# Starting the first layer's input projection inside the norm phase: earlier weight splits on the scalar and GpSimd engines, and the first two projection tiles moved ahead of the attention pipeline

A Trainium2 kernel in raw Bass, reviewed for correctness before it was run.

## The reference

~~~python
import math
import jax, jax.numpy as jnp
from jax import lax
import numpy as np
D_MODEL = 1024
BATCH = 1
SEQ = 1024
DEPTH = 2
N_A_LAYERS = DEPTH // 2
N_B_LAYERS = DEPTH - N_A_LAYERS
A_HEADS = 8
A_HEAD_DIM = 64
A_INNER = A_HEADS * 2 * A_HEAD_DIM
B_HEADS = 16
B_KV_HEADS = 2
B_HEAD_DIM = 64
B_GROUP = B_HEADS // B_KV_HEADS
B_INNER = B_HEADS * B_HEAD_DIM
WINDOW = 128
Q_BLOCK = 128
EPS = 1e-6
ADA_STD = 0.02
kernel_name = "yoco_diffattn_swa_sink_hybrid"
def rms_norm(x, g):
    x32 = x.astype(jnp.float32)
    y = x32 * lax.rsqrt(jnp.mean(x32 * x32, axis=-1, keepdims=True) + EPS)
    return (y * g.astype(jnp.float32)).astype(x.dtype)
def alibi_slopes(n_heads):
    return jnp.asarray(np.array([2.0 ** (-8.0 * (h + 1) / n_heads) for h in range(n_heads)], dtype=np.float32))
def ada_modulation(c, w, b, n_chunks):
    m = jax.nn.silu(c) @ w + b
    return jnp.split(m[:, None, :], n_chunks, axis=-1)
def diff_causal_attention(q, k, v, lam, slopes):
    bsz, seq = q.shape[0], q.shape[1]
    nb = seq // Q_BLOCK
    scale = A_HEAD_DIM ** -0.5
    qb = jnp.moveaxis(q.reshape(bsz, nb, Q_BLOCK, 2 * A_HEADS, A_HEAD_DIM), 1, 0)
    kpos = jnp.arange(seq)
    sub_slopes = jnp.repeat(slopes, 2)[:, None, None]
    lam = lam.astype(jnp.float32)
    def block(args):
        qi, blk = args
        qpos = blk * Q_BLOCK + jnp.arange(Q_BLOCK)
        dist = (qpos[:, None] - kpos[None, :]).astype(jnp.float32)
        s = jnp.einsum('bqhd,bkhd->bhqk', qi, k).astype(jnp.float32) * scale - sub_slopes * dist
        s = jnp.where(dist >= 0, s, -jnp.inf)
        p = jax.nn.softmax(s, axis=-1).reshape(bsz, A_HEADS, 2, Q_BLOCK, seq)
        a = (p[:, :, 0] - lam * p[:, :, 1]).astype(v.dtype)
        return jnp.einsum('bhqk,bkhe->bqhe', a, v)
    o = lax.map(block, (qb, jnp.arange(nb)))
    return jnp.moveaxis(o, 0, 1).reshape(bsz, seq, A_HEADS, 2 * A_HEAD_DIM)
def sliding_window_sink_attention(q, k, v, sinks, slopes):
    bsz, seq = q.shape[0], q.shape[1]
    nb = seq // WINDOW
    scale = B_HEAD_DIM ** -0.5
    qb = q.reshape(bsz, nb, WINDOW, B_KV_HEADS, B_GROUP, B_HEAD_DIM)
    def band(t):
        tb = t.reshape(bsz, nb, WINDOW, B_KV_HEADS, B_HEAD_DIM)
        prev = jnp.concatenate([jnp.zeros_like(tb[:, :1]), tb[:, :-1]], axis=1)
        return jnp.concatenate([prev, tb], axis=2)
    kw, vw = band(k), band(v)
    s = jnp.einsum('bnqkgd,bnskd->bnkgqs', qb, kw).astype(jnp.float32) * scale
    dist = jnp.arange(WINDOW)[:, None] - jnp.arange(2 * WINDOW)[None, :] + WINDOW
    kpos = jnp.arange(nb)[:, None] * WINDOW + jnp.arange(2 * WINDOW)[None, :] - WINDOW
    valid = (dist >= 0) & (dist < WINDOW) & (kpos[:, None, :] >= 0)
    s = s - slopes.reshape(B_KV_HEADS, B_GROUP, 1, 1) * dist.astype(jnp.float32)
    s = jnp.where(valid[:, None, None], s, -jnp.inf)
    sink = sinks.astype(jnp.float32).reshape(1, 1, B_KV_HEADS, B_GROUP, 1)
    m = jnp.maximum(jnp.max(s, axis=-1), sink)
    e = jnp.exp(s - m[..., None])
    p = e / (jnp.sum(e, axis=-1) + jnp.exp(sink - m))[..., None]
    o = jnp.einsum('bnkgqs,bnskd->bnqkgd', p.astype(v.dtype), vw)
    return o.reshape(bsz, seq, B_HEADS, B_HEAD_DIM)
def setup_inputs(seed: int = 0) -> dict:
    key = jax.random.key(seed)
    ks = iter(jax.random.split(key, 32))
    nrm = lambda shape, std: std * jax.random.normal(next(ks), shape, dtype=jnp.float32)
    gain = lambda shape: 1.0 + nrm(shape, 0.02)
    d = D_MODEL
    kv_width = 2 * B_KV_HEADS * B_HEAD_DIM
    return {
        "x": nrm((BATCH, SEQ, d), 1.0),
        "c": nrm((BATCH, d), 1.0),
        "a_norm_g": gain((N_A_LAYERS, d)),
        "a_ada_w": nrm((N_A_LAYERS, d, 3 * d), ADA_STD),
        "a_ada_b": nrm((N_A_LAYERS, 3 * d), 0.02),
        "a_w_in": nrm((N_A_LAYERS, d, 4 * A_INNER), d ** -0.5),
        "a_q_norm_g": gain((N_A_LAYERS, A_HEAD_DIM)),
        "a_k_norm_g": gain((N_A_LAYERS, A_HEAD_DIM)),
        "a_lambda_q1": nrm((N_A_LAYERS, A_HEAD_DIM), 0.1),
        "a_lambda_k1": nrm((N_A_LAYERS, A_HEAD_DIM), 0.1),
        "a_lambda_q2": nrm((N_A_LAYERS, A_HEAD_DIM), 0.1),
        "a_lambda_k2": nrm((N_A_LAYERS, A_HEAD_DIM), 0.1),
        "a_subln_g": gain((N_A_LAYERS, 2 * A_HEAD_DIM)),
        "a_w_out": nrm((N_A_LAYERS, A_INNER, d), A_INNER ** -0.5),
        "kv_norm_g": gain((d,)),
        "kv_ada_w": nrm((d, 2 * d), ADA_STD),
        "kv_ada_b": nrm((2 * d,), 0.02),
        "w_kv": nrm((d, kv_width), d ** -0.5),
        "kv_k_norm_g": gain((B_HEAD_DIM,)),
        "b_norm_g": gain((N_B_LAYERS, d)),
        "b_ada_w": nrm((N_B_LAYERS, d, 3 * d), ADA_STD),
        "b_ada_b": nrm((N_B_LAYERS, 3 * d), 0.02),
        "b_w_in": nrm((N_B_LAYERS, d, 2 * B_INNER), d ** -0.5),
        "b_q_norm_g": gain((N_B_LAYERS, B_HEAD_DIM)),
        "b_sinks": nrm((N_B_LAYERS, B_HEADS), 0.5),
        "b_w_out": nrm((N_B_LAYERS, B_INNER, d), B_INNER ** -0.5),
    }
def reference(x, c, a_norm_g, a_ada_w, a_ada_b, a_w_in, a_q_norm_g, a_k_norm_g,
              a_lambda_q1, a_lambda_k1, a_lambda_q2, a_lambda_k2, a_subln_g, a_w_out,
              kv_norm_g, kv_ada_w, kv_ada_b, w_kv, kv_k_norm_g,
              b_norm_g, b_ada_w, b_ada_b, b_w_in, b_q_norm_g, b_sinks, b_w_out):
    bsz, seq, _ = x.shape
    slopes_a = alibi_slopes(A_HEADS)
    slopes_b = alibi_slopes(B_HEADS)
    h = x
    k_s = v_s = None
    for layer in range(DEPTH):
        if layer < N_A_LAYERS:
            l = layer
            shift, scale, gate = ada_modulation(c, a_ada_w[l], a_ada_b[l], 3)
            u = rms_norm(h, a_norm_g[l]) * (1 + scale) + shift
            q, k, v, z = jnp.split(u @ a_w_in[l], 4, axis=-1)
            q = rms_norm(q.reshape(bsz, seq, 2 * A_HEADS, A_HEAD_DIM), a_q_norm_g[l])
            k = rms_norm(k.reshape(bsz, seq, 2 * A_HEADS, A_HEAD_DIM), a_k_norm_g[l])
            v = v.reshape(bsz, seq, A_HEADS, 2 * A_HEAD_DIM)
            lambda_init = 0.8 - 0.6 * math.exp(-0.3 * l)
            lam = (jnp.exp(jnp.sum(a_lambda_q1[l].astype(jnp.float32) * a_lambda_k1[l].astype(jnp.float32)))
                   - jnp.exp(jnp.sum(a_lambda_q2[l].astype(jnp.float32) * a_lambda_k2[l].astype(jnp.float32)))
                   + lambda_init)
            o = diff_causal_attention(q, k, v, lam, slopes_a)
            o = rms_norm(o, a_subln_g[l]) * (1.0 - lambda_init)
            o = o.reshape(bsz, seq, A_INNER) * jax.nn.silu(z)
            h = h + gate * (o @ a_w_out[l])
            if layer == N_A_LAYERS - 1:
                kv_shift, kv_scale = ada_modulation(c, kv_ada_w, kv_ada_b, 2)
                ukv = rms_norm(h, kv_norm_g) * (1 + kv_scale) + kv_shift
                k_s, v_s = jnp.split(ukv @ w_kv, 2, axis=-1)
                k_s = rms_norm(k_s.reshape(bsz, seq, B_KV_HEADS, B_HEAD_DIM), kv_k_norm_g)
                v_s = v_s.reshape(bsz, seq, B_KV_HEADS, B_HEAD_DIM)
        else:
            l = layer - N_A_LAYERS
            shift, scale, gate = ada_modulation(c, b_ada_w[l], b_ada_b[l], 3)
            u = rms_norm(h, b_norm_g[l]) * (1 + scale) + shift
            q, z = jnp.split(u @ b_w_in[l], 2, axis=-1)
            q = rms_norm(q.reshape(bsz, seq, B_HEADS, B_HEAD_DIM), b_q_norm_g[l])
            o = sliding_window_sink_attention(q, k_s, v_s, b_sinks[l], slopes_b)
            o = o.reshape(bsz, seq, B_INNER) * jax.nn.silu(z)
            h = h + gate * (o @ b_w_out[l])
    return h
_drawn_inputs = setup_inputs
def setup_inputs(seed=0):
    import zlib
    import numpy as np
    out = dict(_drawn_inputs(seed))
    spreads = {}
    factors = {'a_norm_g': 8.0,
     'a_ada_b': 3.403,
     'a_q_norm_g': 8.0,
     'a_k_norm_g': 8.0,
     'a_lambda_q1': 4.281,
     'a_lambda_k1': 8.0,
     'a_lambda_q2': 8.0,
     'a_subln_g': 8.0,
     'kv_norm_g': 8.0,
     'kv_ada_b': 8.0,
     'kv_k_norm_g': 8.0,
     'b_norm_g': 8.0,
     'b_ada_b': 7.593,
     'b_q_norm_g': 8.0,
     'b_sinks': 6.439}
    for name, (base, spread) in spreads.items():
        noise = np.random.default_rng([zlib.crc32(name.encode()), seed]).standard_normal(out[name].shape)
        drawn = base * np.exp(spread * noise) if base else spread * noise
        out[name] = __import__('jax').numpy.asarray(drawn.astype(out[name].dtype))
    for name, factor in factors.items():
        out[name] = (out[name] * factor).astype(out[name].dtype)
    return out
~~~

## The kernel before

This version passed the check below.

Parts that the change does not touch are left out, as marked.

~~~python
from contextlib import ExitStack
import numpy as np
import concourse.bass as bass
from concourse import mybir
F32 = mybir.dt.float32
F32R = mybir.dt.float32r
I32 = mybir.dt.int32
ALU = mybir.AluOpType
ACT = mybir.ActivationFunctionType
AX = mybir.AxisListType
P = 128
SEQ = 1024
D = 1024
NT = SEQ // P
KD = D // P
FW = 512
A_HEADS = 8
B_HEADS = 16
B_UNIT = 4
B_UNITS = B_HEADS // B_UNIT
HD = 64
EPS = 1e-6
LAMBDA_INIT = 0.8 - 0.6
MASKED = -1e30
HUGE = 3e38
ADA0 = 2048
ADAW = 768
C_VEC = 0
C_ADAB = C_VEC + KD
C_GA = C_ADAB + 64
C_GKV = C_GA + KD
C_GB = C_GKV + KD
C_AQK = C_GB + KD
C_SUB = C_AQK + 4 * HD
C_KVK = C_SUB + P
C_BQ = C_KVK + 2 * HD
C_SINK = C_BQ + 4 * HD
C_LAM = C_SINK + B_HEADS
N_PAR = C_LAM + 4 * HD
M_A_SHIFT, M_A_SCALE, M_A_GATE, M_KV_SHIFT, M_KV_SCALE, M_B_SHIFT, M_B_SCALE, M_B_GATE = range(0, 64, 8)
# ... lines 41 to 57 left out
def build(nc, x, par, ada0_w, ada1_w, w_a, w_kv, w_b, out):
    h1 = nc.dram_tensor("h1_scratch", [SEQ, D], F32).ap()
    o_a = nc.dram_tensor("oa_scratch", [SEQ, D], F32).ap()
    o_b = nc.dram_tensor("ob_scratch", [SEQ, D], F32).ap()
    ctx = ExitStack()
    with ctx:
        def sb(name, shape, dt=F32):
            return ctx.enter_context(nc.sbuf_tensor(name, shape, dt))
        def sem(name):
            return ctx.enter_context(nc.semaphore(name))
# ... lines 68 to 114 left out
        def ps(name, shape):
            return ctx.enter_context(nc.psum_tensor(name, shape, F32))
# ... lines 117 to 229 left out
        U_OUT_A, U_KV, U_B, U_OUT_B = A_HEADS, A_HEADS + 2, A_HEADS + 3, A_HEADS + 3 + B_UNITS
        POOL_LO = 4
        DVE_LO = KD - POOL_LO
        def low_ready(eng, unit, unit_a, c):
            if c < DVE_LO:
                eng.wait_ge(w_lo_done, 8 * unit + c + 1)
            else:
                eng.wait_ge(w_lo_pool, POOL_LO * unit_a + c - DVE_LO + 1)
        V_KV, V_B = A_HEADS, A_HEADS + 1
        @block.sync
        def _(sp):
# ... lines 241 to 245 left out
            for c in range(KD):
                sp.dma_start(raw[:, c, :], w_a[0, :, c, :]).then_inc(w_loaded[c], 16)
            def norm_loads(src, n0, stores):
                def slot(blk, i, live):
# ... lines 250 to 256 left out
                pipeline(sp, 4, NT // 4, 0, slot)
            def attn_io(S, units, w_src, unit0, unit_a0, width, o_dram, with_ada):
                def slot(u, i, live):
                    if not live(0) and 1 <= i <= 4:
                        for c in (2 * i - 2, 2 * i - 1):
                            sp.wait_ge(w_lo_done, 8 * (units + unit0) + c + 1)
                            sp.dma_start(raw[:, c, :], w_src[units + 1, :, c, :]).then_inc(w_loaded[c], 16)
                    if not live(0) and i == 4:
                        sp.wait_ge(S.pt, units * NT)
                        for k in range(2):
                            sp.wait_ge(S.st[k], 16 * ((units - 1) * NT // 2 + 1))
                            sp.dma_start(e0[:, k, :], o_dram[k * P:(k + 1) * P, :]).then_inc(c_o[k], 16)
                    if with_ada and live(0):
# ... lines 270 to 272 left out
                    if live(0) and i >= 2:
                        for c in {2: (0, 1), 3: (2, 3), 4: (4, 5), 5: (6, 7)}.get(i, ()):
                            low_ready(sp, u + unit0, u + unit_a0, c)
                            sp.dma_start(raw[:, c, :], w_src[u + 1, :, c, :]).then_inc(w_loaded[c], 16)
                    if live(6):
                        it = (i - 6) % 8
# ... lines 279 to 282 left out
                pipeline(sp, 8, units, 6, slot)
            def out_io(S, units, res_src, o_dram, dst, n0, early, late):
                def slot(blk, i, live):
                    n = 2 * blk + i
                    if live(0) and not isinstance(blk, int):
                        at_least(sp, c_tr, n + n0 - 1)
                        sp.wait_ge(S.st[i], 16 * (blk + (units - 1) * NT // 2 + 1))
                        sp.dma_start(e0[:, i, :], o_dram[bass.ds(n * P, P), :]).then_inc(c_o[i], 16)
                    if live(1):
                        j = (i - 1) % 2
                        if isinstance(blk, int) and blk == 0:
                            for k in range(2):
                                sp.wait_ge(S.st[k], 16 * units * NT // 2)
                        elif not isinstance(blk, int) or i >= 1 or blk:
                            sp.wait_ge(c_sum, n + n0 - 2)
# ... lines 298 to 313 left out
            def kv_weights():
                for c in range(KD):
                    sp.wait_ge(w_lo_done, 8 * (U_OUT_A + 1) + c + 1)
                    sp.dma_start(raw[:, c, 0:256], w_kv[:, c, :]).then_inc(w_loaded[c], 16)
            def next_layer():
                sp.wait_ge(c_tr, NT)
# ... lines 320 to 322 left out
                for c in range(KD):
                    sp.wait_ge(w_lo_done, 8 * U_KV + c + 1)
                    sp.dma_start(raw[:, c, :], w_b[0, :, c, :]).then_inc(w_loaded[c], 16)
            out_io(a, A_HEADS, x, o_a, h1, 0, kv_weights, next_layer)
            norm_loads(h1, NT, True)
# ... lines 328 to 332 left out
        def _(pool):
            pool.memset(ident[:, :], 0.0).then_inc(s_ident, 1)
            pool.wait_ge(s_ident, 1)
            pool.affine_select(out=ident[:, :], in_=ident[:, :], compare_op=ALU.not_equal, fill=1.0, base=0,
                               pattern=[[-1, P]], channel_multiplier=1).then_inc(s_ident, 1)
            pool.wait_ge(s_ident, 2)
            pool.tensor_copy(identr[:, :], ident[:, :]).then_inc(s_ident, 1)
            pool.iota(e1[:, :].bitcast(I32), pattern=[[1, 1024]], base=-896, channel_multiplier=-1).then_inc(bias_step, 1)
            pool.wait_ge(bias_step, 1)
            pool.tensor_copy(bias[:, :], e1[:, :].bitcast(I32)).then_inc(bias_step, 1)
            pool.wait_ge(bias_step, 2)
            pool.tensor_scalar(bias[:, :], bias[:, :], 0.5, 1.0, ALU.mult, ALU.mult).then_inc(bias_step, 1)
            pool.wait_ge(bias_step, 3)
            pool.affine_select(out=bias[:, :], in_=bias[:, :], compare_op=ALU.is_ge, fill=MASKED, base=896,
                               pattern=[[-1, 1024]], channel_multiplier=1).then_inc(bias_a, 1)
            def attn(S, units, u0, unit_a0, zw, is_a):
                zc = FW - zw
                def slot(u, i, live):
                    s = 8 * u + i
                    if live(2):
                        n = s - 2
                        it = (i - 2) % 8
                        st = stage[:, it % 4, :]
                        pool.wait_ge(S.staged, n + 1)
                        pool.wait_ge(S.ez, n + 1)
                        if is_a:
                            pool.tensor_tensor(st[:, zc:FW], st[:, zc:FW], prm[:, C_SUB:C_SUB + P], ALU.mult)
                        stand_alone(pool, pool_passed)
                        pool.tensor_scalar(ez[:, i % 2, 0:zw], ez[:, i % 2, 0:zw], 1.0, 1.0, ALU.add, ALU.mult).then_inc(S.z1, 1)
                    if live(0) and i == 1 and not (not is_a and isinstance(u, int) and u == 0):
                        for c in range(DVE_LO, KD):
                            pool.wait_ge(w_hi_done, 8 * (u + u0) + c + 1)
                            pool.tensor_tensor(w_lo[:, c, :], raw[:, c, :], w_hi[:, c, :].bitcast(F32),
                                               ALU.subtract).then_inc(w_lo_pool, 1)
                    if is_a and live(4):
                        n = s - 4
                        it = (i - 4) % 8
                        st = stage[:, it % 4, :]
                        pool.wait_ge(S.vhi, n + 1)
                        pool.tensor_tensor(vs[:, it, P:256], st[:, 256:384], vs[:, it, 0:P].bitcast(F32),
                                           ALU.subtract).then_inc(S.v, 1)
                    if live(2):
                        n = s - 2
                        st = stage[:, (i - 2) % 4, :]
                        pool.wait_ge(S.zr, n + 1)
                        pool.tensor_tensor(zs[:, (i - 2) % 8, 0:zw], st[:, zc:FW], ez[:, i % 2, 0:zw], ALU.mult).then_inc(S.zg, 1)
                    if live(0) and is_a:
# ... lines 380 to 386 left out
                        else:
# ... lines 388 to 390 left out
                            pool.tensor_tensor(ada_acc, ada_acc, src, ALU.add).then_inc(ada_acc_done, 1)
                pipeline(pool, 8, units, 6, slot)
            def out_sums(n0):
                def slot(blk, i, live):
                    if live(1):
                        n = 2 * blk + i - 1 + n0
                        j = (i - 1) % 2
                        yo = adabuf[:, j * D:(j + 1) * D]
                        pool.wait_ge(c_y, 2 * n + 2)
                        pool.wait_ge(c_res[j], 16 * (blk + n0 // 2 + (1 if j == 0 else 0)))
                        pool.tensor_tensor(yo, yo, stage[:, 2 * j:2 * j + 2, :].rearrange("p a n -> p (a n)"),
                                           ALU.add).then_inc(c_sum, 1)
                pipeline(pool, 2, NT // 2, 1, slot)
            pool.wait_ge(s_const, 3)
            pool.wait_ge(s_lam, 4)
            pool.wait_ge(ada0_mm, 1)
            attn(a, A_HEADS, 0, 0, P, True)
            pool.wait_ge(a.m, 2 * A_HEADS * NT)
            pool.wait_ge(a.comb, A_HEADS * NT)
            pool.iota(qn[:, :].bitcast(I32), pattern=[[1, 256]], base=-P, channel_multiplier=-1).then_inc(bias_step, 1)
            pool.wait_ge(bias_step, 4)
            for j, head in enumerate((0, 1, 8, 9)):
                pool.tensor_copy(bias[:, 256 * j:256 * j + 256], qn[:, :].bitcast(I32)).then_inc(bias_step, 1)
            pool.wait_ge(bias_step, 8)
            for j, head in enumerate((0, 1, 8, 9)):
                pool.tensor_scalar(bias[:, 256 * j:256 * j + 256], bias[:, 256 * j:256 * j + 256],
# ... lines 417 to 424 left out
            def kv_slot(blk, i, live):
                if live(3):
# ... lines 427 to 433 left out
                    pool.tensor_tensor(at_n[:, :, HD:P], v_raw, at_n[:, :, 0:HD].bitcast(F32),
                                       ALU.subtract).then_inc(k_v, 1)
            pipeline(pool, 4, NT // 4, 3, kv_slot)
            attn(b, B_UNITS, U_B, A_HEADS, 256, False)
            out_sums(NT)
        @block.tensor
        def _(pe):
            def adaln_first():
                pe.wait_ge(s_const, 4)
                pe.wait_ge(ada0_used, KD)
                for j in range(ADA0 // P):
                    mm = pe.matmul(ps_p[:, 0, j:j + 1], adabuf[:, j * P:(j + 1) * P], ones[:, :], start=True, stop=True)
                mm.then_inc(ada0_mm, 1)
            def norm(n0, with_kv):
                def slot(blk, i, live):
                    s = 4 * blk + i
                    if live(1):
                        n = s - 1
                        j = (i - 1) % 2
                        dst = (ps_t, ps_s)[j]
                        pe.wait_ge(n_norm, n + n0 + 1)
                        at_least(pe, n_umod_d, n + n0 - 1)
                        at_least(pe, n_umod_a, n + n0 - 1)
                        if with_kv:
                            at_least(pe, k_umod_d, n - 1)
                            at_least(pe, k_umod_a, n - 1)
# ... lines 460 to 471 left out
                    if with_kv and live(2):
# ... lines 473 to 477 left out
                        for c in range(KD):
                            if isinstance(blk, int) and blk == 0 and i == 2:
                                pe.wait_ge(w_lo_done, 8 * U_KV + c + 1)
                            st_hi, st_lo = p_hi[:, c * P:(c + 1) * P], p_lo[:, c * P:(c + 1) * P]
                            o = ps_o[:, it % 2, 0:256]
                            pe.matmul(o, st_hi, w_hi[:, c, 0:256], start=(c == 0), stop=False)
                            pe.matmul(o, st_hi, w_lo[:, c, 0:256], start=False, stop=False)
                            mm = pe.matmul(o, st_lo, w_hi[:, c, 0:256], start=False, stop=(c == KD - 1))
                            if last and c < KD - 1:
                                mm.then_inc(w_free, 1)
                        mm.then_inc(k_mm, 1)
                        if last:
                            pe.wait_ge(k_mm, NT)
                            pe.nop().then_inc(w_free, 1)
                pipeline(pe, 4, NT // 4, 4 if with_kv else 1, slot)
            def gate_rows(k):
                pe.wait_ge(g_cols, k + 1)
                for d in range(KD):
                    mm = pe.matmul(ps_s[:, d * P:(d + 1) * P], adabuf[:, d * P:(d + 1) * P], ident[:, :],
                                   start=True, stop=True)
                mm.then_inc(g_mm, 1)
            def attn(S, units, v0, u0, u_n0, is_a, gate):
                def project(u, it, n, chunks):
                    o = ps_p[:, it % 2, :]
                    if not len(chunks):
                        return
                    if chunks[0] == 0:
                        at_least(pe, S.staged, n - 1)
                    if isinstance(u, int) and u == 0 and chunks[0] == 0:
                        pe.wait_ge(u_ready, u_n0 + it + 1)
                        if not is_a and it == 1:
                            pe.wait_ge(k_kT, NT)
                            pe.wait_ge(k_v, NT)
                    for c in chunks:
                        if it == 0:
                            low_ready(pe, u + u0, u + (0 if is_a else A_HEADS), c)
                        t = slice(it * P, (it + 1) * P)
                        pe.matmul(o, u_hi[:, c, t], w_hi[:, c, :], start=(c == 0), stop=False)
                        pe.matmul(o, u_hi[:, c, t], w_lo[:, c, :], start=False, stop=False)
                        mm = pe.matmul(o, u_lo[:, c, t], w_hi[:, c, :], start=False, stop=(c == KD - 1))
                        if it == NT - 1 and c < KD - 1:
                            mm.then_inc(w_free, 1)
                    if chunks[-1] == KD - 1:
                        mm.then_inc(S.proj, 1)
                        if it == NT - 1:
                            pe.wait_ge(S.proj, n + 1)
                            pe.nop().then_inc(w_free, 1)
                def scores_a(sub, it, n):
                    if sub == 0:
                        pe.wait_ge(S.qkT, n + 1)
                    at_least(pe, S.m, 2 * n + sub)
                    base, nk = score_base(it), (it + 1) * P
                    cuts = [0, nk] if nk <= 512 else [0, 512 - base, nk]
                    for lo_k, hi_k in zip(cuts, cuts[1:]):
                        for o in range(2):
                            mm = pe.matmul(ps_s[:, base + lo_k:base + hi_k], qT[:, it % 2, sub * P:(sub + 1) * P],
                                           kT[:, sub, o, lo_k:hi_k], start=(o == 0), stop=(o == 1))
                    mm.then_inc(S.s, 1)
                def scores_b(part, it, n):
# ... lines 537 to 541 left out
                        for o in range(2):
                            mm = pe.matmul(ps_s[:, j * 256 + w0:j * 256 + 256], qT[:, it % 2, j * P:(j + 1) * P],
                                           kT[:, j // 2, o, (it - 1) * P + w0:(it + 1) * P],
                                           start=(o == 0), stop=(o == 1))
                    mm.then_inc(S.s, 1)
                scores = scores_a if is_a else scores_b
                def slot(u, i, live):
                    s = 8 * u + i
                    n1, n3, n4, n5 = s - 1, s - 3, s - 4, s - 5
                    i1, i3, i4, i5 = (i - 1) % 8, (i - 3) % 8, (i - 4) % 8, (i - 5) % 8
                    u1 = u + (i - 1) // 8
                    late = KD - 1
                    if live(4):
                        scores(0, i4, n4)
                        if not is_a:
                            scores(1, i4, n4)
                    if live(1):
                        project(u1, i1, n1, range(0, 2))
                    if live(4) and is_a:
                        scores(1, i4, n4)
                    if not live(0) and i == 4:
                        pe.wait_ge(S.m, 2 * units * NT)
                        gate_rows(gate)
                    if live(5):
                        pe.wait_ge(S.phi, n5 + 1)
                        pe.wait_ge(S.plo, n5 + 1)
                        if is_a:
                            pe.wait_ge(S.v, n5 + 1)
                            at_least(pe, S.oadd, n5 - 1)
                            if i == 2 and live(10):
                                pe.wait_ge(s_mod, 3 + u)
                            o = ps_o[:, i5 % 2, :]
                            for j in range(i5 + 1):
                                pe.matmul(o[:, 0:256], p_hi[:, j * P:(j + 1) * P], vs[:, j, :], start=(j == 0), stop=False)
                                mm = pe.matmul(o[:, 0:256], p_lo[:, j * P:(j + 1) * P], vs[:, j, :], start=False,
                                               stop=(j == i5))
# ... lines 578 to 591 left out
                                for o in range(2):
                                    c = (2 + sub) * 192 + o * HD
                                    pe.transpose(ps_t[:, (2 * sub + o) * P:(2 * sub + o + 1) * P].bitcast(F32R),
                                                 split[:, c:c + P], identr[:, :])
                            for sub in range(2):
                                mm = pe.transpose(ps_t[:, 512 + sub * P:512 + (sub + 1) * P].bitcast(F32R),
                                                  split[:, sub * 192:sub * 192 + P], identr[:, :])
                        else:
                            for j in range(4):
                                mm = pe.transpose(ps_t[:, j * P:(j + 1) * P].bitcast(F32R),
                                                  split[:, j * 192:j * 192 + P], identr[:, :])
                        mm.then_inc(S.tr, 1)
                    if live(1):
                        project(u1, i1, n1, range(2, late))
                    if live(4):
                        pe.wait_ge(S.comb if is_a else S.e, n4 + 1 if is_a else 2 * n4 + 2)
                        if live(3):
                            pe.wait_ge(S.qkT, n3 + 1)
                        if is_a:
                            for j in range(i4 + 1):
                                mm = pe.transpose(ps_t[:, j * P:(j + 1) * P], e0[:, i4 % 2, j * P:(j + 1) * P], ident[:, :])
                        else:
                            for j in range(8):
                                if i4 > 0 or j % 2 == 1:
                                    mm = pe.transpose(ps_t[:, j * P:(j + 1) * P], e0[:, i4 % 2, j * P:(j + 1) * P],
                                                      ident[:, :])
                        mm.then_inc(S.pt, 1)
                    if live(1):
                        project(u1, i1, n1, range(late, KD))
                    if is_a and i == 0 and live(8):
                        pe.wait_ge(ada_acc_done, 8 * u)
                        pe.wait_ge(S.oadd, n5 + 1)
                        for j in range(ADAW // P):
                            mm = pe.matmul(ps_o[:, i5 % 2, 500 + j:501 + j], ada_acc[:, j * P:(j + 1) * P], ones[:, :],
                                           start=True, stop=True)
                        mm.then_inc(ada_mm, 1)
                pipeline(pe, 8, units, 6, slot)
            def output(n0, u0):
                def slot(blk, i, live):
                    def half(h):
                        n = 2 * blk + i - 1 + n0
# ... lines 633 to 637 left out
                        for c in range(KD):
                            if isinstance(blk, int) and blk == 0:
                                pe.wait_ge(w_lo_done, 8 * (u0 + h) + c + 1)
                            hi = oT[:, 2 * j, c * P:(c + 1) * P]
                            lo = oT[:, 2 * j + 1, c * P:(c + 1) * P]
# ... lines 643 to 650 left out
                        n = 2 * blk + i + n0
                        pe.wait_ge(c_o[i], 16 * (blk + n0 // 2 + 1))
                        at_least(pe, c_lo, n)
                        for d in range(KD):
                            mm = pe.transpose(ps_t[:, d * P:(d + 1) * P], e0[:, i, d * P:(d + 1) * P], ident[:, :])
                        mm.then_inc(c_tr, 1)
                    if live(1):
                        half(1)
                pipeline(pe, 2, NT // 2, 1, slot)
            pe.wait_ge(s_ident, 3)
            adaln_first()
            norm(0, False)
            attn(a, A_HEADS, 0, 0, 0, True, 0)
            output(0, U_OUT_A)
            norm(NT, True)
            attn(b, B_UNITS, V_B, U_B, NT, False, 1)
            output(NT, U_OUT_B)
        @block.scalar
        def _(act):
            def split_hi(unit, c, dst, free_at, width=FW):
                act.wait_ge(w_loaded[c], 16 * (unit + 1))
                at_least(act, w_free, free_at)
                act.activation(dst, raw[:, c, 0:width], ACT.Copy).then_inc(w_hi_done, 1)
            def norm(n0, with_kv):
                def slot(blk, i, live):
                    s = 4 * blk + i
                    n1, n3, n4 = s - 1, s - 3, s - 4
                    if live(0):
                        act.wait_ge(n_x[i % 2], 16 * (2 * blk + n0 // 2 + i // 2 + 1))
                        at_least(act, n_var, s + n0)
                        at_least(act, n_ss, s + n0)
                        if n0 and isinstance(blk, int) and blk == 0 and i == 0:
                            act.wait_ge(c_sum, NT - 1)
                        act.activation(stage[:, 0:2, :].rearrange("p a n -> p (a n)"), e0[:, i % 2, :], ACT.Square,
# ... lines 685 to 690 left out
                    if live(1):
                        src = (ps_t, ps_s)[(i - 1) % 2]
                        if n0 and isinstance(blk, int) and blk == 0 and i == 1:
                            act.wait_ge(c_sum, NT)
                        act.wait_ge(n_tr, n1 + n0 + 1)
                        at_least(act, u_ready, n1 + n0)
                        k, shift = (2, M_B_SHIFT) if with_kv else (0, M_A_SHIFT)
# ... lines 698 to 709 left out
                    if with_kv and live(4):
                        act.wait_ge(k_tr, n4 + 1)
                        act.activation(kT[:, :, :, bass.ds(n4 * P, P)].rearrange("p a b t -> p (a b) t"),
                                       ps_p[:, 1, :].rearrange("p (g t) -> p g t", t=P), ACT.Copy).then_inc(k_kT, 1)
                    if live(0):
                        act.wait_ge(n_var, s + n0 + 1)
# ... lines 716 to 723 left out
                    if live(1):
                        act.wait_ge(n_umod_d, n1 + n0 + 1)
                        act.wait_ge(n_umod_a, n1 + n0 + 1)
                        if n0:
                            if isinstance(blk, int) and blk == 0 and i == 1:
                                act.wait_ge(c_mm, 2 * NT)
                        act.activation(u_hi[:, :, bass.ds(n1 * P, P)], e1[:, :].rearrange("p (d t) -> p d t", t=P),
                                       ACT.Copy).then_inc(n_hi, 1)
                        if with_kv:
                            act.wait_ge(k_umod_d, n1 + 1)
                            act.wait_ge(k_umod_a, n1 + 1)
                            at_least(act, k_mm, n1)
                            act.activation(p_hi[:, :], stage[:, 2:4, :].rearrange("p a n -> p (a n)"),
                                           ACT.Copy).then_inc(k_hi, 1)
                    if live(0) and not n0:
                        c = i if isinstance(blk, int) and blk == 0 else 4 + i
                        split_hi(0, c, w_hi[:, c, :], 0)
                    if with_kv and live(3):
                        act.wait_ge(k_kn, n3 + 1)
                        at_least(act, k_tr, n3)
                        act.activation(split[:, 0:384].rearrange("p (g c) -> p g c", c=192)[:, :, 0:HD],
                                       qn[:, 0:P].rearrange("p (g c) -> p g c", c=HD), ACT.Copy).then_inc(k_shi, 1)
                    if n0 and not live(0) and i in (1, 2):
                        for c in range(4 * i - 4, 4 * i):
                            split_hi(U_B, c, w_hi[:, c, :], 8 * V_KV + c + 1)
                pipeline(act, 4, NT // 4, 4, slot)
            def attn(S, units, v0, u0, is_a):
                zw = P if is_a else 256
                def exps(part, it, n):
# ... lines 753 to 765 left out
                def slot(u, i, live):
                    s = 8 * u + i
                    n2, n3, n4, n5 = s - 2, s - 3, s - 4, s - 5
                    i2, i3, i4, i5 = (i - 2) % 8, (i - 3) % 8, (i - 4) % 8, (i - 5) % 8
                    def split_next(chunks):
                        if isinstance(u, int) and u == 0:
                            return
# ... lines 773 to 780 left out
                    if live(2):
                        act.wait_ge(S.proj, n2 + 1)
                        at_least(act, S.ssum, n2)
                        act.activation(sq[:, :], ps_p[:, i2 % 2, 0:256], ACT.Square).then_inc(S.sq, 1)
                        at_least(act, S.zg, n2 - 1)
                        if is_a:
                            at_least(act, S.v, n2 - 3)
                        act.activation(stage[:, i2 % 4, :], ps_p[:, i2 % 2, :], ACT.Copy).then_inc(S.staged, 1)
                        act.wait_ge(S.staged, n2 + 1)
                        act.activation(ez[:, i2 % 2, 0:zw], stage[:, i2 % 4, FW - zw:FW], ACT.Exp, scale=-1.0).then_inc(S.ez, 1)
                    if live(0) and i == 1:
# ... lines 792 to 854 left out
                pipeline(act, 8, units, 6, slot)
            def output(n0, u0, free_at, after_first):
                def slot(blk, i, live):
                    if live(0):
# ... lines 859 to 883 left out
            output(0, U_OUT_A, 8 * A_HEADS, kv_weights)
            act.wait_ge(s_mod, 5 + A_HEADS)
            norm(NT, True)
            attn(b, B_UNITS, V_B, U_B, False)
            output(NT, U_OUT_B, 8 * (V_B + B_UNITS), lambda: None)
        @block.vector
        def _(dve):
            def split_lo(unit, c, dst, hi, width=FW, step=1, done=w_lo_done):
                dve.wait_ge(w_hi_done, 8 * unit + c + 1)
                dve.tensor_tensor(dst, raw[:, c, 0:width], hi.bitcast(F32), ALU.subtract).then_inc(done, step)
            def newton(v, y, w, sem_y0, y0_at, step, step_at, out_rs, sem_rs):
                dve.wait_ge(sem_y0, y0_at)
# ... lines 896 to 907 left out
            def norm(n0, with_kv):
                def slot(blk, i, live):
# ... lines 910 to 919 left out
                    if live(1):
                        src = (ps_t, ps_s)[(i - 1) % 2]
                        if n0 and isinstance(blk, int) and blk == 0 and i == 1:
                            dve.wait_ge(c_sum, NT)
                        dve.wait_ge(n_tr, n1 + n0 + 1)
                        at_least(dve, u_ready, n1 + n0)
                        modulate(src, lambda d: e1[:, d * P:(d + 1) * P], 2 if with_kv else 0,
# ... lines 927 to 952 left out
                    if live(1):
                        dve.wait_ge(n_hi, n1 + n0 + 1)
                        dve.tensor_tensor(u_lo[:, :, bass.ds(n1 * P, P)], e1[:, :].rearrange("p (d t) -> p d t", t=P),
                                          u_hi[:, :, bass.ds(n1 * P, P)].bitcast(F32), ALU.subtract).then_inc(u_ready, 1)
                    if not n0 and isinstance(blk, int) and blk == 0 and i < DVE_LO:
                        split_lo(0, i, w_lo[:, i, :], w_hi[:, i, :], step=8 - i if i == DVE_LO - 1 else 1)
                    if keys:
# ... lines 960 to 962 left out
                        dve.tensor_tensor(sp3[:, :, HD:2 * HD], qn[:, 0:P].rearrange("p (g c) -> p g c", c=HD),
                                          sp3[:, :, 0:HD].bitcast(F32), ALU.subtract).then_inc(k_split, 1)
                    if with_kv and live(1):
                        dve.wait_ge(k_hi, n1 + 1)
                        dve.tensor_tensor(p_lo[:, :], stage[:, 2:4, :].rearrange("p a n -> p (a n)"),
                                          p_hi[:, :].bitcast(F32), ALU.subtract).then_inc(k_lo, 1)
                    if n0 and not live(0) and i in (1, 2):
                        for c in range(4 * i - 4, 4 * i):
# ... lines 971 to 979 left out
            def gate_table(k):
# ... lines 981 to 983 left out
                last.then_inc(g_tab, 1)
            def attn(S, units, u0, is_a, gate, gate_col, y_done):
                zw = P if is_a else 256
                def masked_max(part, it, n):
# ... lines 988 to 1004 left out
                def slot(u, i, live):
# ... lines 1006 to 1009 left out
                    stats = not (first and i < 2) and (is_a or live(2))
                    def split_next(chunks):
                        if first:
                            return
                        for c in chunks:
                            split_lo(u + u0, c, w_lo[:, c, :], w_hi[:, c, :], step=8 - c if c == DVE_LO - 1 else 1)
                    def normalise():
# ... lines 1017 to 1022 left out
                        if live(2):
                            dve.wait_ge(S.rs, s - 1)
                            dve.wait_ge(S.staged, n2 + 1)
                            at_least(dve, S.split, n2)
                            g0 = C_AQK if is_a else C_BQ
# ... lines 1028 to 1094 left out
                    def second_part():
                        if live(4):
# ... lines 1097 to 1099 left out
                            if not is_a:
                                at_least(dve, S.ratio, 2 * n4)
                                dve.wait_ge(S.m, 2 * n4 + 2)
                                dve.tensor_tensor(esnk[:, :], negm[:, i4 % 2, :], nsink[:, :], ALU.subtract).then_inc(b_snk, 1)
                    if live(4) and i == 4 and not first:
                        at_least(dve, S.m, 2 * n4)
# ... lines 1106 to 1171 left out
                    if live(2):
# ... lines 1173 to 1176 left out
                        dve.tensor_tensor(sp3[:, :, HD:2 * HD], qn[:, :].rearrange("p (g c) -> p g c", c=HD),
                                          sp3[:, :, 0:HD].bitcast(F32), ALU.subtract).then_inc(S.split, 1)
                    if is_a:
                        finish()
# ... lines 1181 to 1193 left out
                pipeline(dve, 8, units, 6, slot)
            def output(n0, u0, k, after_first):
                def slot(blk, i, live):
                    if live(0):
# ... lines 1198 to 1207 left out
                    if live(1):
# ... lines 1209 to 1214 left out
                        for half in range(2):
                            dve.wait_ge(c_mm, 2 * n + half + 1)
                            t = slice(half * FW, (half + 1) * FW)
                            dve.tensor_tensor(adabuf[:, j * D + half * FW:j * D + (half + 1) * FW],
                                              (ps_p, ps_o)[j][:, half, :], e1[:, t], ALU.mult).then_inc(c_y, 1)
                    if isinstance(blk, int) and blk == 0 and i == 1:
                        after_first()
# ... lines 1222 to 1242 left out
            dve.wait_ge(s_cexp, 2)
            dve.tensor_tensor(lamt[:, 4:5], lamt[:, 2:3], lamt[:, 3:4], ALU.subtract).then_inc(s_lam, 1)
            dve.wait_ge(s_lam, 5)
            dve.tensor_scalar(lamt[:, 6:7], lamt[:, 4:5], LAMBDA_INIT, -1.0, ALU.add, ALU.mult).then_inc(s_lam, 1)
# ... lines 1247 to 1266 left out
            attn(a, A_HEADS, 0, True, 0, M_A_GATE, 0)
            dve.wait_ge(s_mod, 3 + A_HEADS)
            dve.scalar_tensor_tensor(out=smod[:, 1, :], in0=mod[:, M_KV_SCALE:M_KV_SCALE + KD], scalar=1.0,
                                     in1=prm[:, C_GKV:C_GKV + KD], op0=ALU.add, op1=ALU.mult).then_inc(s_mod, 1)
# ... lines 1271 to 1275 left out
            output(0, U_OUT_A, 0, kv_weights)
            dve.wait_ge(s_mod, 5 + A_HEADS)
            norm(NT, True)
            dve.wait_ge(bias_b, 1)
            attn(b, B_UNITS, U_B, False, 1, M_B_GATE, NT)
            output(NT, U_OUT_B, 1, lambda: None)
def kernel(**inputs):
# ... lines 1283 to 1310 left out
    args = [nc.dram_tensor(k, v.shape, F32, kind="ExternalInput").ap() for k, v in arrays.items()]
    args.append(nc.dram_tensor("h_out", (SEQ, D), F32, kind="ExternalOutput").ap())
# ... lines 1313 to 1316 left out
~~~

## The change

The tensor engine is lightly used while layer A's input is normalised, so the first two token tiles of unit 0 are projected in the last two slots of that phase instead of in attention slots 1 and 2. To have the weights ready in time, the scalar engine splits two weight chunks per slot during the first norm block, and GpSimd computes the low halves of chunks 4 to 7 before it enters the attention pipeline. `project` becomes a shared function of the tensor program, and attention skips the two tiles already done. Layer B keeps its former schedule.

~~~diff
--- before.py
+++ after.py
@@ -344,8 +344,13 @@
             pool.tensor_scalar(bias[:, :], bias[:, :], 0.5, 1.0, ALU.mult, ALU.mult).then_inc(bias_step, 1)
             pool.wait_ge(bias_step, 3)
             pool.affine_select(out=bias[:, :], in_=bias[:, :], compare_op=ALU.is_ge, fill=MASKED, base=896,
                                pattern=[[-1, 1024]], channel_multiplier=1).then_inc(bias_a, 1)
+            def last_chunks_low(unit):
+                for c in range(DVE_LO, KD):
+                    pool.wait_ge(w_hi_done, 8 * unit + c + 1)
+                    pool.tensor_tensor(w_lo[:, c, :], raw[:, c, :], w_hi[:, c, :].bitcast(F32),
+                                       ALU.subtract).then_inc(w_lo_pool, 1)
             def attn(S, units, u0, unit_a0, zw, is_a):
                 zc = FW - zw
                 def slot(u, i, live):
                     s = 8 * u + i
@@ -358,13 +363,10 @@
                         if is_a:
                             pool.tensor_tensor(st[:, zc:FW], st[:, zc:FW], prm[:, C_SUB:C_SUB + P], ALU.mult)
                         stand_alone(pool, pool_passed)
                         pool.tensor_scalar(ez[:, i % 2, 0:zw], ez[:, i % 2, 0:zw], 1.0, 1.0, ALU.add, ALU.mult).then_inc(S.z1, 1)
-                    if live(0) and i == 1 and not (not is_a and isinstance(u, int) and u == 0):
-                        for c in range(DVE_LO, KD):
-                            pool.wait_ge(w_hi_done, 8 * (u + u0) + c + 1)
-                            pool.tensor_tensor(w_lo[:, c, :], raw[:, c, :], w_hi[:, c, :].bitcast(F32),
-                                               ALU.subtract).then_inc(w_lo_pool, 1)
+                    if live(0) and i == 1 and not (isinstance(u, int) and u == 0):
+                        last_chunks_low(u + u0)
                     if is_a and live(4):
                         n = s - 4
                         it = (i - 4) % 8
                         st = stage[:, it % 4, :]
@@ -400,8 +402,9 @@
                         pool.wait_ge(c_res[j], 16 * (blk + n0 // 2 + (1 if j == 0 else 0)))
                         pool.tensor_tensor(yo, yo, stage[:, 2 * j:2 * j + 2, :].rearrange("p a n -> p (a n)"),
                                            ALU.add).then_inc(c_sum, 1)
                 pipeline(pool, 2, NT // 2, 1, slot)
+            last_chunks_low(0)
             pool.wait_ge(s_const, 3)
             pool.wait_ge(s_lam, 4)
             pool.wait_ge(ada0_mm, 1)
             attn(a, A_HEADS, 0, 0, P, True)
@@ -443,8 +446,33 @@
                 pe.wait_ge(ada0_used, KD)
                 for j in range(ADA0 // P):
                     mm = pe.matmul(ps_p[:, 0, j:j + 1], adabuf[:, j * P:(j + 1) * P], ones[:, :], start=True, stop=True)
                 mm.then_inc(ada0_mm, 1)
+            def project(S, is_a, u, it, n, chunks):
+                o = ps_p[:, it % 2, :]
+                if not len(chunks):
+                    return
+                if chunks[0] == 0:
+                    at_least(pe, S.staged, n - 1)
+                if isinstance(u, int) and u == 0 and chunks[0] == 0:
+                    pe.wait_ge(u_ready, (0 if is_a else NT) + it + 1)
+                    if not is_a and it == 1:
+                        pe.wait_ge(k_kT, NT)
+                        pe.wait_ge(k_v, NT)
+                for c in chunks:
+                    if it == 0:
+                        low_ready(pe, u + (0 if is_a else U_B), u + (0 if is_a else A_HEADS), c)
+                    t = slice(it * P, (it + 1) * P)
+                    pe.matmul(o, u_hi[:, c, t], w_hi[:, c, :], start=(c == 0), stop=False)
+                    pe.matmul(o, u_hi[:, c, t], w_lo[:, c, :], start=False, stop=False)
+                    mm = pe.matmul(o, u_lo[:, c, t], w_hi[:, c, :], start=False, stop=(c == KD - 1))
+                    if it == NT - 1 and c < KD - 1:
+                        mm.then_inc(w_free, 1)
+                if chunks[-1] == KD - 1:
+                    mm.then_inc(S.proj, 1)
+                    if it == NT - 1:
+                        pe.wait_ge(S.proj, n + 1)
+                        pe.nop().then_inc(w_free, 1)
             def norm(n0, with_kv):
                 def slot(blk, i, live):
                     s = 4 * blk + i
                     if live(1):
@@ -488,41 +516,18 @@
                         mm.then_inc(k_mm, 1)
                         if last:
                             pe.wait_ge(k_mm, NT)
                             pe.nop().then_inc(w_free, 1)
+                    if not n0 and isinstance(blk, int) and blk == 1 and live(0) and i >= 2:
+                        project(a, True, 0, i - 2, i - 2, range(KD))
                 pipeline(pe, 4, NT // 4, 4 if with_kv else 1, slot)
             def gate_rows(k):
                 pe.wait_ge(g_cols, k + 1)
                 for d in range(KD):
                     mm = pe.matmul(ps_s[:, d * P:(d + 1) * P], adabuf[:, d * P:(d + 1) * P], ident[:, :],
                                    start=True, stop=True)
                 mm.then_inc(g_mm, 1)
-            def attn(S, units, v0, u0, u_n0, is_a, gate):
-                def project(u, it, n, chunks):
-                    o = ps_p[:, it % 2, :]
-                    if not len(chunks):
-                        return
-                    if chunks[0] == 0:
-                        at_least(pe, S.staged, n - 1)
-                    if isinstance(u, int) and u == 0 and chunks[0] == 0:
-                        pe.wait_ge(u_ready, u_n0 + it + 1)
-                        if not is_a and it == 1:
-                            pe.wait_ge(k_kT, NT)
-                            pe.wait_ge(k_v, NT)
-                    for c in chunks:
-                        if it == 0:
-                            low_ready(pe, u + u0, u + (0 if is_a else A_HEADS), c)
-                        t = slice(it * P, (it + 1) * P)
-                        pe.matmul(o, u_hi[:, c, t], w_hi[:, c, :], start=(c == 0), stop=False)
-                        pe.matmul(o, u_hi[:, c, t], w_lo[:, c, :], start=False, stop=False)
-                        mm = pe.matmul(o, u_lo[:, c, t], w_hi[:, c, :], start=False, stop=(c == KD - 1))
-                        if it == NT - 1 and c < KD - 1:
-                            mm.then_inc(w_free, 1)
-                    if chunks[-1] == KD - 1:
-                        mm.then_inc(S.proj, 1)
-                        if it == NT - 1:
-                            pe.wait_ge(S.proj, n + 1)
-                            pe.nop().then_inc(w_free, 1)
+            def attn(S, units, is_a, gate):
                 def scores_a(sub, it, n):
                     if sub == 0:
                         pe.wait_ge(S.qkT, n + 1)
                     at_least(pe, S.m, 2 * n + sub)
@@ -550,14 +555,15 @@
                     n1, n3, n4, n5 = s - 1, s - 3, s - 4, s - 5
                     i1, i3, i4, i5 = (i - 1) % 8, (i - 3) % 8, (i - 4) % 8, (i - 5) % 8
                     u1 = u + (i - 1) // 8
                     late = KD - 1
+                    projected = is_a and isinstance(u, int) and u == 0 and i in (1, 2)
                     if live(4):
                         scores(0, i4, n4)
                         if not is_a:
                             scores(1, i4, n4)
-                    if live(1):
-                        project(u1, i1, n1, range(0, 2))
+                    if live(1) and not projected:
+                        project(S, is_a, u1, i1, n1, range(0, 2))
                     if live(4) and is_a:
                         scores(1, i4, n4)
                     if not live(0) and i == 4:
                         pe.wait_ge(S.m, 2 * units * NT)
@@ -600,10 +606,10 @@
                             for j in range(4):
                                 mm = pe.transpose(ps_t[:, j * P:(j + 1) * P].bitcast(F32R),
                                                   split[:, j * 192:j * 192 + P], identr[:, :])
                         mm.then_inc(S.tr, 1)
-                    if live(1):
-                        project(u1, i1, n1, range(2, late))
+                    if live(1) and not projected:
+                        project(S, is_a, u1, i1, n1, range(2, late))
                     if live(4):
                         pe.wait_ge(S.comb if is_a else S.e, n4 + 1 if is_a else 2 * n4 + 2)
                         if live(3):
                             pe.wait_ge(S.qkT, n3 + 1)
@@ -615,10 +621,10 @@
                                 if i4 > 0 or j % 2 == 1:
                                     mm = pe.transpose(ps_t[:, j * P:(j + 1) * P], e0[:, i4 % 2, j * P:(j + 1) * P],
                                                       ident[:, :])
                         mm.then_inc(S.pt, 1)
-                    if live(1):
-                        project(u1, i1, n1, range(late, KD))
+                    if live(1) and not projected:
+                        project(S, is_a, u1, i1, n1, range(late, KD))
                     if is_a and i == 0 and live(8):
                         pe.wait_ge(ada_acc_done, 8 * u)
                         pe.wait_ge(S.oadd, n5 + 1)
                         for j in range(ADAW // P):
@@ -659,12 +665,12 @@
                 pipeline(pe, 2, NT // 2, 1, slot)
             pe.wait_ge(s_ident, 3)
             adaln_first()
             norm(0, False)
-            attn(a, A_HEADS, 0, 0, 0, True, 0)
+            attn(a, A_HEADS, True, 0)
             output(0, U_OUT_A)
             norm(NT, True)
-            attn(b, B_UNITS, V_B, U_B, NT, False, 1)
+            attn(b, B_UNITS, False, 1)
             output(NT, U_OUT_B)
         @block.scalar
         def _(act):
             def split_hi(unit, c, dst, free_at, width=FW):
@@ -734,11 +740,11 @@
                             act.wait_ge(k_umod_a, n1 + 1)
                             at_least(act, k_mm, n1)
                             act.activation(p_hi[:, :], stage[:, 2:4, :].rearrange("p a n -> p (a n)"),
                                            ACT.Copy).then_inc(k_hi, 1)
-                    if live(0) and not n0:
-                        c = i if isinstance(blk, int) and blk == 0 else 4 + i
-                        split_hi(0, c, w_hi[:, c, :], 0)
+                    if not n0 and isinstance(blk, int) and blk == 0:
+                        for c in (2 * i, 2 * i + 1):
+                            split_hi(0, c, w_hi[:, c, :], 0)
                     if with_kv and live(3):
                         act.wait_ge(k_kn, n3 + 1)
                         at_least(act, k_tr, n3)
                         act.activation(split[:, 0:384].rearrange("p (g c) -> p g c", c=192)[:, :, 0:HD],
~~~

## The check

The check is the build for the chip, then a run in the instruction-level simulator with its race detector on. The run must end, and the outputs must be finite and agree with the reference within bounds. The ways it can end:

A. it passes
B. a data race: two accesses to the same memory (SBUF, PSUM or DRAM) that nothing orders, a PSUM bank conflict among them
C. a semaphore race: a wait that different increments can meet, or an increment or clear that is not ordered with a wait and can change what the wait sees
D. deadlock or hang: instructions wait on each other for ever, whether the build finds the cycle, the simulator stops, or the run times out
E. NaN or inf turns up in an output or on the way
F. wrong values: finite, but they differ from the reference by more than the check allows
G. a read of memory that was never written or still holds another tile's data, or an access out of bounds
H. the build refuses the kernel: no space, an operand or instruction that the hardware rules do not allow, or a check of the builder such as low-precision accumulation
I. the chip stops the program with an error

## The review, before the run

**Whether the early projection is emitted, and exactly once (least trusted).** The call sits under `isinstance(blk, int) and blk == 1 and live(0) and i >= 2`. Attention skips the same tiles under `projected = is_a and isinstance(u, int) and u == 0 and i in (1, 2)`.
- If `pipeline` passes block 1 as a Python int when there are `NT // 4` = 2 blocks, tiles 0 and 1 are projected at s = 6 and 7, once each.
- If block 1 is a one-trip register loop, the call is never emitted. Tile 2 then waits for `S.staged` >= 1 while ACT waits for `S.proj` >= 1, which is a deadlock.
- The helper is not shown. The old `else 4 + i` and the `bass.ds(n1 * P, P)` slices hint at a register. The explicit new test for int 1 suggests that the two-block case is unrolled. This stays open.

**w_hi_done.** ACT now splits c = 0,1 / 2,3 / 4,5 / 6,7 in slots 0 to 3 of block 0. That is eight increments in chunk order, as before. DVE's wait for i + 1 in slot i is met no later than before. All eight `raw` loads are issued ahead of the norm work, so `w_loaded[c]` cannot depend on ACT's norm work.

**w_lo_pool.** `last_chunks_low(0)` gives 4. Units 1 to 7 give 28, for 32 in all. The old u = 0 trip is excluded, so nothing is counted twice. Layer B's unit 0 was already skipped on this engine, so its offset `POOL_LO * A_HEADS` = 32 still holds.

**GpSimd moved ahead of its waits.** It now blocks on `w_hi_done` 5 to 8 before waiting on `s_const`, `s_lam` and `ada0_mm`. ACT reaches 5 in slot 2. `s_ident` and `bias_a` are raised before this point, and nothing shown in the norm phase needs a later GpSimd instruction, so no cycle appears. The `w_lo` writes follow ACT's slot-1 modulation, and therefore also follow all use of the first modulation weights.

**PE at s = 6, 7.** It waits for `u_ready` >= 1 and >= 2, `w_lo_done` up to 4 (chunk 3 steps by 5, to 8) and `w_lo_pool` up to 4. All are produced from block 0 work, after transposes PE has already issued. No cycle.

**ps_p.** Bank 0 held the `adaln_first` columns. Their reader precedes modulation, which precedes `u_ready` >= 1, so the overwrite is ordered. Bank 1 is first used by tile 1. Layer A's norm uses only `ps_t` and `ps_s`, so no other engine shares a bank. Each accumulation group runs c = 0 to 7 without interruption, with `start` on the first matmul. Tile 2 reuses bank 0 after `S.staged` >= 1, which follows both ACT reads.

**S.proj reached earlier.** It no longer implies that PE has transposed tile 7. ACT itself waits for that tile's `n_tr` in the norm drain before attention. Later writers of `ps_t`, `ps_s` and `e0` are chained through `S.staged`, `S.split` and `S.qkT`.

**u_hi/u_lo.** PE reads columns of tiles 0 and 1 while ACT and DVE write later tiles' columns. The ranges are disjoint, and `u_ready` follows `n_hi`.

**raw and w_free.** SP reloads `raw` during the live slots of attention only after `low_ready`. In `project`, `w_free` is still raised only at `it == NT - 1`. The reuse gates do not change.

**Refactor.** `project` rebuilds the old offsets: 0 or `NT` for `u_ready`, and 0 or `U_B` for `low_ready`. The removed `v0`, `u0` and `u_n0` have no other visible use in the PE attention code. An omitted use would be a Python error. Shapes, dtypes and the sum order per tile are the same.

Chances: A 67%, B 5%, C 2%, D 19%, E 1%, F 2%, G 1%, H 3%, I 0%.

Forecast: A.

## The result

The version passed the check.

## Why

The check passed. No run with a part left out is shown, so every broken variant below is reasoned from the code and marked not run.

**The early projection is emitted, once per tile.** PE makes the call under `blk == 1 and live(0) and i >= 2`, as `project(a, True, 0, i - 2, i - 2, range(KD))`. That is s = 6 for tile 0 and s = 7 for tile 1. Attention drops the same tiles through `projected`.

The pass supports the reading that block 1 is a Python int. Suppose the call were missing. In PE's order, tile 2's `at_least(pe, S.staged, n - 1)` (value 1) stands before any matmul that raises `S.proj`. In ACT's order, `act.wait_ge(S.proj, n2 + 1)` (value 1) stands before the copy that raises `S.staged`. Each would wait for the other (not run). Had `projected` been left off instead, `S.proj` would run two ahead, and ACT could read a bank before its tile was complete (not run).

**Moving ACT's splits earlier is needed for progress, not only for speed.** At s = 6 PE first issues the transposes of tile 5. It then waits in `low_ready` for all eight low halves. Chunk 7 needs `w_hi_done` >= 8.
- Now ACT reaches 8 in slot 3 of block 0. Its `n_tr` wait there is for 3, that is for tile 2, whose transposes PE issued in slot 3.
- With the old `4 + i` schedule, chunk 7 came in ACT's slot 7, after a wait for `n_tr` >= 7. Tile 6's transposes stand in PE's slot 7, after the projection in which PE would be waiting. PE would wait for GpSimd, GpSimd for ACT, and ACT for PE (not run).

The other waits are also met by early work. `u_ready` >= 1 and >= 2 come from DVE slots 1 and 2. `w_lo_done` reaches 8 in DVE slot 3 (three steps of 1, then one of 5).

**GpSimd counts.** `last_chunks_low(0)` adds 4 and units 1 to 7 add 28, which makes 32. This equals `POOL_LO * A_HEADS`, the offset layer B uses. Without the wider exclusion `not (isinstance(u, int) and u == 0)`, unit 0 would be split twice. The counter would then stand 4 ahead, so PE could read `w_lo` of the next unit before it was rewritten (not run).

**PSUM.** `adaln_first` wrote columns of `ps_p` bank 0. The modulation that needs those columns precedes `u_ready` >= 1, and that wait precedes tile 0's first matmul. Tile 1 takes bank 1, and tile 2 returns to bank 0 only after `S.staged` >= 1. The call carries `not n0`, which keeps it out of the second norm, where `ps_p[:, 1, :]` holds transposed keys.

**Earlier `S.proj`.** It now rises before PE transposes tile 7. ACT waits for that tile's `n_tr` in its own norm drain, so it cannot start attention sooner.

**Weight reuse.** In `project`, `w_free` is still raised only at `it == NT - 1`, and SP still waits in `low_ready` before it reloads `raw` during the live slots of attention.

**Not settled.** `pipeline` itself, the first modulation's buffers and some waits are in lines left out. For those only the pass speaks. No time is shown, so the gain is unknown.

## On a chip

No chip run is shown. The SBUF page of the Trainium skill says a GpSimd instruction that reads SBUF and a VectorE instruction with two SBUF inputs lock each other out of a shared port, so the GpSimd subtractions now lying in the norm phase may delay VectorE there, and the gain in time stays open. How closely the chip's float32r products match the simulator's is also open; nothing shown settles it.

## The review in hindsight

The forecast was right. The deciding step was the list of what PE waits for at s = 6 and 7, closed by "All are produced from block 0 work, after transposes PE has already issued." Its main doubt, whether block 1 is an int, lay in a helper that is left out. The review correctly worked out that a missing call would be a deadlock.

Two gaps remain. It treated the ACT reordering as harmless ("as before", "no later than before"), which was right, but did not say that the old order would have closed a cycle through tile 6's transposes. The lines for both orders were visible.

It also ordered the early `w_lo` writes after the first modulation, but did not ask the same of `w_hi`. ACT now writes `w_hi` chunk 1 in slot 0 instead of slot 1, before that modulation. The pass shows no harm from it.

## What to carry to other kernels

When work is hoisted into an earlier phase of an in-order engine, list every semaphore value it waits for. For each one, find the slot of the producing engine and the waits that stand before it there; none may need, directly or through another engine, an instruction that the hoisting engine issues later. Then recount each counter whose increments moved, over all units, and check that the old place skips exactly the trips the new place does.
